# A change to a kernel

A Trainium2 kernel in raw Bass. Each change is traced through the code before it is run; then its result is given, and at the end why.

## The inputs

From the reference program:

~~~python
D_MODEL = 1024
BATCH = 1
SEQ = 256
DEPTH = 2
N_A_LAYERS = DEPTH // 2
N_B_LAYERS = DEPTH - N_A_LAYERS
N_DENSE = (DEPTH + 1) // 2
N_MOE = DEPTH // 2
DN_HEADS = 8
DN_DK = 128
DN_DV = 128
DN_CONV = 4
DN_CHUNK = 64
SW_Q_HEADS = 16
SW_KV_HEADS = 4
SW_HEAD_DIM = 64
SW_WINDOW = 128
SW_BLOCK = 128
D_FF = 2816
N_EXPERTS = 8
TOP_K = 2
D_EXPERT = 2816
DEEP_ALPHA = (2 * DEPTH) ** 0.25
DEEP_BETA = (8 * DEPTH) ** -0.25
LN_EPS = 1e-5
RMS_EPS = 1e-6
kernel_name = "yoco_deltanet_swa_sink_alibi_moe_deepnorm"
_drawn_inputs = setup_inputs
def setup_inputs(seed: int = 0) -> dict:
    key = jax.random.key(seed)
    ks = jax.random.split(key, 20)
    f32 = jnp.float32
    D = D_MODEL
    def nrm(k, shape, scale):
        return jax.random.normal(k, shape, f32) * scale
    dn_in_width = 2 * DN_HEADS * DN_DK + 2 * DN_HEADS * DN_DV + 2 * DN_HEADS
    dt = jnp.exp(jax.random.uniform(ks[3], (N_A_LAYERS, DN_HEADS), f32,
                                    math_log(1e-3), math_log(1e-1)))
    dt_bias = dt + jnp.log(-jnp.expm1(-dt))
    n_kv = SW_KV_HEADS * SW_HEAD_DIM
    w_k = nrm(ks[7], (D, n_kv), D ** -0.5)
    w_v = nrm(ks[8], (D, n_kv), D ** -0.5 * DEEP_BETA)
    return {
        "x": jax.random.normal(ks[0], (BATCH, SEQ, D), f32),
        "dn_w_in": nrm(ks[1], (N_A_LAYERS, D, dn_in_width), D ** -0.5),
        "dn_conv_w": nrm(ks[2], (N_A_LAYERS, DN_CONV, 2 * DN_HEADS * DN_DK + DN_HEADS * DN_DV), DN_CONV ** -0.5),
        "dn_a_log": jnp.log(jax.random.uniform(ks[4], (N_A_LAYERS, DN_HEADS), f32, 1.0, 16.0)),
        "dn_dt_bias": dt_bias,
        "dn_norm_w": 1.0 + nrm(ks[5], (N_A_LAYERS, DN_DV), 0.02),
        "dn_w_out": nrm(ks[6], (N_A_LAYERS, DN_HEADS * DN_DV, D), (DN_HEADS * DN_DV) ** -0.5 * DEEP_BETA),
        "w_kv_shared": jnp.concatenate([w_k, w_v], axis=1),
        "sw_w_q": nrm(ks[9], (N_B_LAYERS, D, SW_Q_HEADS * SW_HEAD_DIM), D ** -0.5),
        "sw_sinks": nrm(ks[10], (N_B_LAYERS, SW_Q_HEADS), 1.0),
        "sw_w_out": nrm(ks[11], (N_B_LAYERS, SW_Q_HEADS * SW_HEAD_DIM, D), (SW_Q_HEADS * SW_HEAD_DIM) ** -0.5 * DEEP_BETA),
        "ffn_w_gu": nrm(ks[12], (N_DENSE, D, 2 * D_FF), D ** -0.5),
        "ffn_w_down": nrm(ks[13], (N_DENSE, D_FF, D), D_FF ** -0.5 * DEEP_BETA),
        "moe_w_router": nrm(ks[14], (N_MOE, D, N_EXPERTS), D ** -0.5),
        "moe_w_gu": nrm(ks[15], (N_MOE, N_EXPERTS, D, 2 * D_EXPERT), D ** -0.5),
        "moe_w_down": nrm(ks[16], (N_MOE, N_EXPERTS, D_EXPERT, D), D_EXPERT ** -0.5 * DEEP_BETA),
        "ln_g": 1.0 + nrm(ks[17], (DEPTH, 2, D), 0.02),
        "ln_b": nrm(ks[18], (DEPTH, 2, D), 0.02),
    }
def setup_inputs(seed=0):
    import zlib
    import numpy as np
    out = dict(_drawn_inputs(seed))
    spreads = {}
    factors = {'dn_norm_w': 8.0, 'sw_sinks': 4.658}
    for name, (base, spread) in spreads.items():
        noise = np.random.default_rng([zlib.crc32(name.encode()), seed]).standard_normal(out[name].shape)
        drawn = base * np.exp(spread * noise) if base else spread * noise
        out[name] = __import__('jax').numpy.asarray(drawn.astype(out[name].dtype))
    for name, factor in factors.items():
        out[name] = (out[name] * factor).astype(out[name].dtype)
    return out
~~~

## The kernel

This version passes the check below. Parts that the changes do not touch are left out, as marked.

~~~python
from contextlib import ExitStack
import concourse.bass as bass
from concourse import mybir
ALU = mybir.AluOpType
ACT = mybir.ActivationFunctionType
AX = mybir.AxisListType
F32 = mybir.dt.float32
F32R = mybir.dt.float32r
U32 = mybir.dt.uint32
I32 = mybir.dt.int32
P = 128
BIG = 1.0e30
# ... lines 13 to 16 left out
def trunk(nc, x_in, w_in, conv_w, a_log, dt_bias, norm_w, w_out, w_kv, w_q, sinks, w_o, w_gu, w_down,
          w_router, moe_gu, moe_down, ln_g, ln_b, out):
    _, T, D = x_in.shape
    NB = T // P
    KD = D // P
# ... lines 22 to 26 left out
    HKV = 4
# ... lines 28 to 52 left out
    with ctx:
# ... lines 54 to 73 left out
        ps = ctx.enter_context(nc.psum_tensor("ps", [P, 8, 512], F32))
# ... lines 75 to 120 left out
        with ExitStack() as a:
            kT2 = sb("kT2", [P, HKV, 2, T], where=a)
            vB = sb("vB", [P, NB, HKV * HD], where=a)
            qT = sb("qT", [P, KD, T], where=a)
# ... lines 125 to 157 left out
        row = sb("row", [P, 6, NB, 1], I32)
# ... lines 159 to 161 left out
        before = sb("before", [P, E, E])
# ... lines 163 to 197 left out
        o_mm, o_sq, o_ms, o_rms, o_done = (sem(f"o_{n}") for n in ("mm", "sq", "ms", "rms", "done"))
# ... lines 199 to 201 left out
        kB_act, kB_dve, vB_here, qB_here = sem("kB_act"), sem("kB_dve"), sem("vB_here"), sem("qB_here")
# ... lines 203 to 242 left out
        def _(sp_):
            def load(j, it, src, view, **dims):
# ... lines 245 to 247 left out
                for half in range(2):
                    if len(dst.shape) == 4:
                        d, s = dst[:, :, half, :], src[:, :, half, :]
                    else:
                        k = slice(half * dst.shape[1] // 2, (half + 1) * dst.shape[1] // 2)
# ... lines 253 to 309 left out
        def _(pool):
# ... lines 311 to 355 left out
            for gr in range(4):
                s = slice(4 * gr, 4 * gr + 4)
# ... lines 358 to 360 left out
            for gr in range(4):
                s = slice(4 * gr, 4 * gr + 4)
# ... lines 363 to 371 left out
            for gr in range(4):
                s = slice(4 * gr, 4 * gr + 4)
# ... lines 374 to 412 left out
            link(pool.memset(kT2[64:128, :, 0, :], 0.0))
            link(pool.memset(kT2[0:64, :, 1, :], 0.0))
# ... lines 415 to 467 left out
        def _(act):
# ... lines 469 to 540 left out
            for gr in range(4):
                s = slice(4 * gr, 4 * gr + 4)
# ... lines 543 to 575 left out
            for q in range(4, 4 * 7):
                s = slice(4 * (q % 4), 4 * (q % 4) + 4)
# ... lines 578 to 639 left out
            for m in range(2):
                copy(kT2[0:64, 2 * m, 0, :], ps[0:64, m, 0:T]).then_inc(kB_act, 1)
                copy(kT2[64:128, 2 * m, 1, :], ps[0:64, m, 0:T]).then_inc(kB_act, 1)
            cut_hi(U_KV + 1 + AHEAD)
            def queries(u):
                used(U_Q + u)
                for m in range(2):
                    copy(qT[:, 2 * u + m, :], ps[:, Q_BANK[u % 2], m * T:(m + 1) * T],
# ... lines 648 to 780 left out
        def _(dve):
# ... lines 782 to 848 left out
            half = slice(0, UNIT // 2), slice(UNIT // 2, UNIT)
# ... lines 850 to 904 left out
            for gr in range(4):
                s = slice(4 * gr, 4 * gr + 4)
# ... lines 907 to 912 left out
            for gr in range(4):
                s = slice(4 * gr, 4 * gr + 4)
# ... lines 915 to 926 left out
            for i in range(8):
                gr, hs = i % 4, slice(4 * (i % 2), 4 * (i % 2) + 4)
# ... lines 929 to 939 left out
            def decayed(gr):
                s = slice(4 * gr, 4 * gr + 4)
# ... lines 942 to 945 left out
            def join(q):
                s = slice(4 * (q % 4), 4 * (q % 4) + 4)
# ... lines 948 to 977 left out
            def mean_square(gr):
                b, hs = gr // 2, slice(4 * (gr % 2), 4 * (gr % 2) + 4)
                dve.wait_ge(o_sq, gr + 1)
                s = slice(4 * gr, 4 * gr + 4)
                dve.scalar_tensor_tensor(out=ms[:, s], in0=ms[:, s], scalar=1.0 / DK, in1=ss[:, 0, hs, b],
                                         op0=ALU.mult, op1=ALU.add).then_inc(o_ms, 1)
            def gated(gr):
                dve.wait_ge(o_rms, gr + 1)
                for i in range(4):
                    n_ = 4 * gr + i
                    h = 4 * (gr % 2) + i
                    last = dve.scalar_tensor_tensor(out=Tm[:, n_, :], in0=ps[:, O_BANK[gr], i * P:(i + 1) * P],
                                                    scalar=fo[:, n_:n_ + 1], in1=zn[:, gr // 2, h * P:(h + 1) * P],
                                                    op0=ALU.mult, op1=ALU.mult)
                last.then_inc(o_done, 1)
            dve.wait_ge(zn_done, 2)
            mean_square(0)
            mean_square(1)
            gated(0)
            gated(1)
            mean_square(2)
            turn(1, (0, 1))
            gated(2)
            mean_square(3)
            gated(3)
            turn(1, (2, 3))
            for u in range(2):
                cut_lo(U_OUT + u + AHEAD)
            norm(0, 0, U_OUT + 3)
            turn(2)
            for u in range(2, 4):
                cut_lo(U_OUT + u + AHEAD)
            def ffn_rest(c):
                dve.wait_ge(ffn_hi, c + 1)
                s = slice(2 * c, 2 * c + 2)
                dve.tensor_tensor(hT_lo[:, s, :], hf[:, c % 2, :].rearrange("p (m t) -> p m t", m=2),
                                  hT_hi[:, s, :].bitcast(F32), ALU.subtract).then_inc(ffn_lo, 1)
            def add_part(c, t):
                dve.wait_ge(ffn_part, 2 * c + t + 1)
                if t == 0 and c >= 1:
                    dve.wait_ge(ffn_silu, c)
                if t == 1 and c >= 1:
                    dve.wait_ge(ffn_act, c)
                bank = 4 * (c % 2) + 2 * t
                dve.tensor_tensor(whole[:, t, :].rearrange("p (m t) -> p m t", m=2), ps[:, bank:bank + 2, 0:T],
                                  part[:, t, :].rearrange("p (m t) -> p m t", m=2), ALU.add).then_inc(ffn_sum, 1)
            for c in range(FC):
                cut_lo(U_GU + 2 * c + AHEAD)
                add_part(c, 0)
                if c >= 1:
                    ffn_rest(c - 1)
                cut_lo(U_GU + 2 * c + 1 + AHEAD)
                add_part(c, 1)
                dve.wait_ge(ffn_sum, 2 * c + 2)
                dve.wait_ge(ffn_silu, c + 1)
                if c >= 2:
                    dve.wait_ge(ffn_lo, c - 1)
                dve.tensor_tensor(hf[:, c % 2, :], whole[:, 1, :], sg[:, c % 2, :], ALU.mult).then_inc(ffn_act, 1)
            ffn_rest(FC - 1)
            for u in range(FC - 2):
                cut_lo(U_DOWN + u + AHEAD)
            norm(1, 4, U_DOWN + FC - 1)
            turn(3)
            for u in range(FC - 2, FC):
                cut_lo(U_DOWN + u + AHEAD)
            cut_lo(U_KV + AHEAD)
            used(U_KV)
            for m in range(2):
                dve.tensor_copy(kT2[0:64, 2 * m + 1, 0, :], ps[64:128, m, 0:T]).then_inc(kB_dve, 1)
                dve.tensor_copy(kT2[64:128, 2 * m + 1, 1, :], ps[64:128, m, 0:T]).then_inc(kB_dve, 1)
            cut_lo(U_KV + 1 + AHEAD)
            used(U_KV + 1)
            dve.tensor_copy(vB[:, :, :], ps[:, 6:8, 0:HKV * HD]).then_inc(vB_here, 1)
            dve.wait_ge(sink_here, 16)
            dve.wait_ge(consts, 4)
            def scores(gi):
                st = gi % 2
                dve.wait_ge(sc_mm, gi + 1)
                if gi >= 3:
                    dve.wait_ge(pt_mm, 3 * (gi - 2))
                for i in range(GQ):
                    slope = 2.0 ** (-8.0 * (GQ * gi + i + 1) / HQ)
# ... lines 1060 to 1066 stand in the diff
                link(dve.tensor_reduce(smax[:, st, 0, :], sS[:, gi % 3, :, 0:P], AX.X, ALU.max))
                step(dve.tensor_reduce(smax[:, st, 1, :], sS[:, gi % 3, :, P:3 * P], AX.X, ALU.max))
                skb = sk[:, GQ * gi:GQ * gi + GQ].unsqueeze(1).to_broadcast([P, NB, GQ])
                step(dve.tensor_tensor(smax[:, st, :, :], smax[:, st, :, :], skb, ALU.max))
                link(dve.tensor_scalar(nmax[:, st, :, :], smax[:, st, :, :], -1.0, None, ALU.mult))
                dve.tensor_tensor(ske[:, st, :, :], skb, smax[:, st, :, :], ALU.subtract).then_inc(sc_max, 1)
            def probs(gi):
                st = gi % 2
                dve.wait_ge(sc_exp, gi + 1)
                step(dve.tensor_tensor(ssum[:, st, :, :], ssum[:, st, :, :], ske[:, st, :, :], ALU.add))
                step(dve.reciprocal(sinv[:, st, :, :], ssum[:, st, :, :]))
                dve.tensor_tensor(sS[:, gi % 3, :, 0:P], sS[:, gi % 3, :, 0:P], over(sinv[:, st, 0, :]), ALU.mult)
                dve.tensor_tensor(sS[:, gi % 3, :, P:3 * P], sS[:, gi % 3, :, P:3 * P], over(sinv[:, st, 1, :], 2 * P),
                                  ALU.mult).then_inc(sc_prob, 1)
            def attended(gi):
                dve.wait_ge(pv_hi, gi + 1)
                s = slice(2 * gi, 2 * gi + 2)
                dve.tensor_tensor(oT_lo[:, s, :], ps[:, 6, :].rearrange("p (k t) -> p k t", k=2),
                                  oT_hi[:, s, :].bitcast(F32), ALU.subtract).then_inc(pv_lo, 1)
            cut_lo(U_Q + 0 + AHEAD)
            scores(0)
            cut_lo(U_Q + 1 + AHEAD)
            scores(1)
            probs(0)
            cut_lo(U_Q + 2 + AHEAD)
            scores(2)
            probs(1)
            attended(0)
            scores(3)
            probs(2)
            attended(1)
            probs(3)
            attended(2)
            cut_lo(U_Q + 3 + AHEAD)
            cut_lo(U_O + 0 + AHEAD)
            attended(3)
            cut_lo(U_O + 1 + AHEAD)
            norm(2, 0, U_O + 3)
            dve.wait_ge(turned, 20)
            dve.tensor_copy(xT_part(xTf, 3), ps[:, 7, :].rearrange("p (k t) -> p k t", k=4)).then_inc(xT_dve, 1)
            each = [P, NB, E]
            square = [P, NB * E, E]
            other = lgs[:, :, :].unsqueeze(2).to_broadcast([P, NB, E, E])
            own = lgs[:, :, :].unsqueeze(3).to_broadcast([P, NB, E, E])
            def by_block(t):
                return t.rearrange("p (b e) f -> p b e f", b=NB)
            dve.wait_ge(consts, 3)
            dve.wait_ge(lg_mm, 2)
            step(dve.tensor_copy(lgs[:, :, :], ps[:, 4, 0:NB * E].rearrange("p (b e) -> p b e", b=NB)))
            link(dve.tensor_tensor(by_block(tied[:, :, :]), other, own, ALU.is_equal))
            link(dve.tensor_tensor(by_block(beaten[:, :, 0:E]), other, own, ALU.is_gt))
            settle()
            step(dve.tensor_tensor(by_block(beaten[:, :, E:2 * E]), by_block(tied[:, :, :]),
                                   before[:, :, :].unsqueeze(1).to_broadcast([P, NB, E, E]), ALU.mult))
            step(dve.tensor_reduce(rank[:, :, :], by_block(beaten[:, :, :]), AX.X, ALU.add))
            dve.tensor_scalar(sel[:, :, :], rank[:, :, :], 2.0, None, ALU.is_lt).then_inc(sel_here, 1)
            dve.wait_ge(sel_here, 1)
            dve.wait_ge(pos_mm, 1)
            step(dve.tensor_tensor(place[:, :, :], ps[:, 5, 0:NB * E].rearrange("p (b e) -> p b e", b=NB), sel[:, :, :], ALU.mult))
            for b in range(NB):
                last = dve.tensor_scalar(oneh[:, b, :], iota[:, :], place[:, b, 0:1], None, ALU.is_equal)
            last.then_inc(oneh_here, 1)
            cut_lo(U_O + 2 + AHEAD)
            def route():
                for i in range(2):
                    link(dve.tensor_scalar(pick[:, i, :, :], rank[:, :, :], float(i), None, ALU.is_equal))
                where = rowno[:, 0, :].rearrange("p (b e) -> p b e", b=NB)
                link(dve.tensor_tensor(where, place[:, :, :], first_row[:, :].unsqueeze(1).to_broadcast(each), ALU.add))
                link(dve.tensor_tensor(stored[:, 0, :, :], place[:, :, :], last_place[:, :].unsqueeze(1).to_broadcast(each), ALU.is_le))
                link(dve.tensor_scalar(stored[:, 1, :, :], place[:, :, :], float(P), None, ALU.is_gt))
                settle()
                step(dve.tensor_tensor(rowno[:, 1:3, :], stored[:, :, :, :].rearrange("p q b e -> p q (b e)"),
                                       rowno[:, 0:1, :].to_broadcast([P, 2, NB * E]), ALU.mult))
                link(dve.tensor_tensor(prow[:, :, :, :].rearrange("p (q i) b e -> p q i (b e)", i=2),
                                       pick[:, :, :, :].rearrange("p i b e -> p i (b e)").unsqueeze(1).to_broadcast([P, 3, 2, NB * E]),
                                       rowno[:, :, :].unsqueeze(2).to_broadcast([P, 3, 2, NB * E]), ALU.mult))
                for i in range(2):
                    link(dve.tensor_tensor(top[:, i, :, :], pick[:, i, :, :], lgs[:, :, :], ALU.mult))
                dve.wait_ge(pos_mm, 2)
                link(dve.tensor_reduce(cmax[:, :], ps[:, 4, 2 * E:3 * E], AX.X, ALU.max))
# ... lines 1147 to 1238 left out
            def add_spread(n_, b, i):
                dve.wait_ge(spread, n_)
                c = slice(512 * i, 512 * i + 512)
# ... lines 1242 to 1262 left out
        def _(pe):
            def mm(dst, lhsT, rhs, start, stop):
                return pe.matmul(dst, lhsT, rhs, start=start, stop=stop)
# ... lines 1266 to 1286 left out
            def to_channels(j, banks, turned_now=None, halves_of=range(2)):
# ... lines 1288 to 1291 left out
                for m in halves_of:
                    dst = banks[m]
                    c = slice(m * P, m * P + P)
# ... lines 1295 to 1306 left out
            def to_tokens(units, k0, nk, first, final, dsts, a_hi, a_lo, norm_follows=False, need=None):
                width = dsts[0][0].shape[1]
                for b in range(NB):
                    t = slice(b * P, b * P + P)
# ... lines 1311 to 1406 left out
            for gr in range(4):
# ... lines 1408 to 1413 left out
                t = slice(P * (gr // 2), P * (gr // 2) + P)
# ... lines 1415 to 1431 left out
            def second(q):
# ... lines 1433 to 1435 left out
                for i in range(4):
                    n_ = 4 * (q % 4) + i
                    c = slice(i * P, (i + 1) * P)
# ... lines 1439 to 1452 left out
            pe.wait_ge(kscaled, 2)
            def group(bank, products, s):
                for i in range(4):
                    for n_, (lhsT, rhs) in enumerate(products(i)):
                        last = mm(ps[:, bank, i * P:(i + 1) * P], lhsT, rhs, n_ == 0, n_ == len(products(i)) - 1)
                last.then_inc(s, 1)
            for hh in range(2):
                group(hh, lambda i: [(Nm[:, 4 * hh + i, :], vb[:, 0, 4 * hh + i, :])], scan_mm)
            for hh in range(2):
                group(2 + hh, lambda i: [(kt[:, 1, 4 * hh + i, :], Nm[:, H + 4 * hh + i, :])], scan_mm)
            for hh in range(2):
                pe.wait_ge(scan_ev, hh + 1)
                group(4 + hh, lambda i: [(kt[:, 0, 4 * hh + i, :], vb[:, 0, 4 * hh + i, :])], scan_mm)
            for hh in range(2):
                group(6 + hh, lambda i: [(DT[:, 4 * hh + i, :], vb[:, 0, 4 * hh + i, :])], o_mm)
            for hh in range(2):
                pe.wait_ge(scan_ev, 4 + hh + 1)
                group(hh, lambda i: [(Nm[:, H + 4 * hh + i, :], vb[:, 1, 4 * hh + i, :]),
                                     (W_[:, 4 * hh + i, :], S_[:, 4 * hh + i, :])], scan_mm)
            def turn_out(groups):
                turn(1, lambda b, k: Tm[:, b * H + k, :], lambda s: pe.wait_ge(o_done, s + 1), groups)
            for hh in range(2):
                pe.wait_ge(scan_ev, 6 + hh + 1)
                pe.wait_ge(qg_here, 1)
                group(2 + hh, lambda i: [(conv[:, 4 * hh + i, P:T], S_[:, 4 * hh + i, :]),
                                         (DT[:, H + 4 * hh + i, :], vb[:, 1, 4 * hh + i, :])], o_mm)
                if hh == 0:
                    turn_out((0, 1))
            def project_out_block(u, b):
                ready(U_OUT + u)
                w_hi = slot(hi, U_OUT + u).rearrange("p (k n) -> p k n", k=2)
                w_lo = slot(lo, U_OUT + u).rearrange("p (k n) -> p k n", k=2)
                t = slice(b * P, b * P + P)
                for kk in range(2):
                    k = 2 * u + kk
                    for n_, (a, w) in enumerate(((out_hi, w_hi), (out_hi, w_lo), (out_lo, w_hi))):
                        for i in range(2):
                            last = mm(ps[:, 2 * b + i, :], a[:, k, t], w[:, kk, i * 512:(i + 1) * 512], k == 0 and n_ == 0, False)
                if b == NB - 1:
                    last.then_inc(unit_used, 1)
            pe.wait_ge(turn_lo, 4 + 2)
            project_out_block(0, 0)
            turn_out((2, 3))
            project_out_block(1, 0)
            turned_in(1)
            project_out_block(0, 1)
            project_out_block(1, 1)
            to_tokens([U_OUT + 2, U_OUT + 3], 4, 2, False, True, halves(0), out_hi, out_lo, True)
            turn_x(2, 1)
            def both_parts(j, bank, turned_now):
                ready(j)
                w_hi = slot(hi, j).rearrange("p (k n) -> p k n", k=KD)
                w_lo = slot(lo, j).rearrange("p (k n) -> p k n", k=KD)
                for m in range(2):
                    c = slice(m * P, m * P + P)
                    for k in range(KD):
                        if m == 0 and k % 4 == 0 and turned_now is not None:
                            pe.wait_ge(turn_lo, 4 * turned_now + 3 + k // 4)
                        mm(ps[:, bank + m, :], w_hi[:, k, c], xT_both[:, k, :, :].rearrange("p q t -> p (q t)"), k == 0, False)
                        last = mm(ps[:, bank + m, 0:T], w_lo[:, k, c], xT_hi[:, k, :], False, k == KD - 1)
                last.then_inc(unit_used, 1)
            for c in range(FC):
                if c >= 2:
                    pe.wait_ge(ffn_act, c - 1)
                for t in range(2):
                    both_parts(U_GU + 2 * c + t, 4 * (c % 2) + 2 * t, 2 if (c, t) == (0, 0) else None)
            pe.wait_ge(ffn_act, FC - 1)
            for u in range(FC - 2):
                pe.wait_ge(ffn_lo, u + 1)
                to_tokens([U_DOWN + u], 2 * u, 2, u == 0, False, halves(4), hT_hi, hT_lo)
            pe.wait_ge(ffn_lo, FC)
            to_tokens([U_DOWN + FC - 2, U_DOWN + FC - 1], 2 * (FC - 2), 2, False, True, halves(4), hT_hi, hT_lo, True)
            turn_x(3, 2)
            to_channels(U_KV, [ps[:, m, 0:T] for m in range(2)], 3)
            to_tokens([U_KV + 1], 0, KD, True, True, [[ps[:, 6 + b, 0:HKV * HD]] for b in range(NB)], xT_hi, xT_lo)
            def queries(gi, halves_of=range(2)):
                if gi >= 2:
                    pe.wait_ge(qB_here, 2 * gi - 2)
                to_channels(U_Q + gi, [ps[:, Q_BANK[gi % 2], m * T:(m + 1) * T] for m in range(2)], None, halves_of)
            def scores(gi, heads=range(GQ)):
# ... lines 1533 to 1543 stand in the diff
                if r == 0:
                    pe.wait_ge(sc_prob, gi + 1)
                n_ = 3 * gi + r
                if n_ >= 2:
                    pe.wait_ge(pt_taken, n_ - 1)
                for q in range(4):
                    i, c = (q, 0) if r == 0 else (2 * r - 2 + q // 2, 1 + q % 2)
                    last = pe.transpose(ps[:, 4 + n_ % 2, q * P:(q + 1) * P], sS[:, gi % 3, i, c * P:(c + 1) * P], ident[:, :])
                last.then_inc(pt_mm, 1)
            def values(gi, r):
                pe.wait_ge(pt_taken, 3 * gi + r + 1)
                if gi and r == 0:
                    pe.wait_ge(pv_lo, gi)
                v = slice(gi * HD, (gi + 1) * HD)
                for i in range(GQ) if r == 0 else (2 * r - 2, 2 * r - 1):
                    o = 64 * (i % 2)
                    c = (i // 2) * T
                    if r == 0:
                        mm(ps[o:o + 64, 6, c:c + P], vB[:, 0, v], pT[:, i, :], True, True)
                    else:
                        mm(ps[o:o + 64, 6, c + P:c + T], vB[:, 0, v], pT[:, 4 + 2 * i, :], True, False)
                        last = mm(ps[o:o + 64, 6, c + P:c + T], vB[:, 1, v], pT[:, 5 + 2 * i, :], False, True)
                if r == 2:
                    last.then_inc(pv_mm, 1)
            def middle(gi):
                values(gi, 0)
                turn_probs(gi, 2)
                values(gi, 1)
            def begin(gi):
                turn_probs(gi, 0)
                turn_probs(gi, 1)
            def project_out(u, b, kk):
                if (b, kk) == (0, 0):
                    pe.wait_ge(pv_lo, u + 1)
                    ready(U_O + u)
                w_hi = slot(hi, U_O + u).rearrange("p (k n) -> p k n", k=2)
                w_lo = slot(lo, U_O + u).rearrange("p (k n) -> p k n", k=2)
                t = slice(b * P, b * P + P)
                k = 2 * u + kk
                for n_, (a, w) in enumerate(((oT_hi, w_hi), (oT_hi, w_lo), (oT_lo, w_hi))):
                    for i in range(2):
                        last = mm(ps[:, 2 * b + i, :], a[:, k, t], w[:, kk, i * 512:(i + 1) * 512], k == 0 and n_ == 0, False)
                if (b, kk) == (1, 1):
                    last.then_inc(unit_used, 1)
            pe.wait_ge(kB_act, 4)
            pe.wait_ge(kB_dve, 4)
            queries(0)
            queries(1, (0,))
            pe.wait_ge(vB_here, 1)
            pe.wait_ge(consts, 4)
            scores(0)
            queries(1, (1,))
            queries(2, (0,))
            scores(1)
            queries(2, (1,))
            queries(3, (0,))
            scores(2)
            begin(0)
            queries(3, (1,))
            middle(0)
            scores(3, (0, 1))
            values(0, 2)
            scores(3, (2, 3))
            begin(1)
            pe.wait_ge(qB_here, 8)
            project_out(0, 0, 0)
            middle(1)
            project_out(0, 0, 1)
            values(1, 2)
            pe.wait_ge(sc_bias, 4)
            project_out(0, 1, 0)
            begin(2)
            project_out(0, 1, 1)
            middle(2)
            project_out(1, 0, 0)
            values(2, 2)
            project_out(1, 0, 1)
            begin(3)
            project_out(1, 1, 0)
            middle(3)
# ... lines 1624 to 1667 left out
            def experts(p):
# ... lines 1669 to 1689 left out
                def turn_of(it, final):
                    for b in range(2):
                        s = E * p + b + 2 * it
                        for l in range(PER_E):
# ... lines 1694 to 1717 left out
                            else:
# ... lines 1719 to 1725 left out
                                if p == 0 and final and b == 1 and l == PER_E - 1:
                                    last_unit(w_hi, w_lo)
                                    continue
# ... lines 1729 to 1775 left out
~~~

## The check

Each version is built for the chip and then run in the instruction-level simulator with its race detector on. The run must end, and the outputs must be finite and agree with the reference within bounds. A version can fail by a data race, a semaphore race, a deadlock, NaN or inf, wrong values, a read of memory that it has not written, or a refusal by the build. The simulator fills memory that was never written with NaN and refuses most reads of bytes that still belong to an earlier tile. The race detector takes semaphore waits and drains, with what follows from them, as order. Queue order serves between TensorE's matmuls and transposes, except in the row-tile case below; on another engine it does not order a compute instruction's write after an earlier compute instruction's read, whatever the distance. It also counts as data races, when nothing orders them, two engines on one PSUM bank and 32-partition quadrant, reads included; two matmuls from different row tiles of one tiling mode into one bank and quadrant; and two Pool instructions in which different Q7 cores both read or both write the same 16 partitions, the cores being counted from each operand's start partition. A wait on an engine's compute instruction covers its earlier compute instructions. Most reads of SBUF or PSUM bytes last written under another tensor's name are refused, padding included.

## Change 1, to the kernel above

~~~diff
--- before.py
+++ after.py
@@ -1060,7 +1060,7 @@
                     dve.scalar_tensor_tensor(out=sS[:, gi % 3, i, 0:P], in0=dist[:, 0:P], scalar=-slope,
                                              in1=ps[:, 7, i * P:(i + 1) * P], op0=ALU.mult, op1=ALU.add)
                     last = dve.scalar_tensor_tensor(out=sS[:, gi % 3, i, P:3 * P], in0=dist[:, P:3 * P], scalar=-slope,
-                                                    in1=ps[:, 2 + i // 2, (i % 2) * T:(i % 2) * T + T],
+                                                    in1=ps[:, 2 + i % 2, (i // 2) * T:(i // 2) * T + T],
                                                     op0=ALU.mult, op1=ALU.add)
                 last.then_inc(sc_bias, 1)
                 dve.wait_ge(sc_bias, gi + 1)
@@ -1533,11 +1533,16 @@
                 pe.wait_ge(qB_here, 2 * gi + 2)
                 if gi:
                     pe.wait_ge(sc_bias, gi)
-                for i in heads:
-                    q = qT[:, 2 * gi + i // 2, :]
-                    k = kT2[:, gi, i % 2, :]
-                    mm(ps[:, 7, i * P:(i + 1) * P], q[:, 0:P], k[:, 0:P], True, True)
-                    last = mm(ps[:, 2 + i // 2, (i % 2) * T:(i % 2) * T + T], q[:, P:T], k, True, True)
+                for i, b in ((0, 0), (1, 1), (0, 1), (1, 0), (2, 1), (3, 0), (3, 1), (2, 0)):
+                    if i not in heads:
+                        continue
+                    r = slice(64 * (i % 2), 64 * (i % 2) + 64)
+                    q = qT[r, 2 * gi + i // 2, b * P:(b + 1) * P]
+                    k = kT2[r, gi, i % 2, :]
+                    if b == 0:
+                        last = mm(ps[:, 7, i * P:(i + 1) * P], q, k[:, 0:P], True, True)
+                    else:
+                        last = mm(ps[:, 2 + i % 2, (i // 2) * T:(i // 2) * T + T], q, k, True, True)
                 if GQ - 1 in heads:
                     last.then_inc(sc_mm, 1)
             def turn_probs(gi, r):
~~~

### Trace

1. The diff, hunk by hunk.
 - DVE `scores(gi)`: the `in1` of the wide operation moves from bank `2 + i // 2`, column `(i % 2) * T`, to bank `2 + i % 2`, column `(i // 2) * T`. The bank 7 read and `sc_bias` are kept.
 - PE `scores(gi, heads)`: the loop over `heads` becomes a fixed list of eight (head, block) pairs filtered by `heads`. `qT` and `kT2` are cut to 64 partitions by `r`. The wide products go to banks 2 and 3 by the new mapping, the narrow ones to bank 7. `sc_mm` is still incremented on `last`.

2. Do writer and reader of banks 2 and 3 agree? With T = 256, the writer uses head 0 → bank 2, columns 0:256; head 1 → bank 3, 0:256; head 2 → bank 2, 256:512; head 3 → bank 3, 256:512. The DVE reads `ps[:, 2 + i % 2, (i // 2) * T:(i // 2) * T + T]`, the same four regions. Each is 1 KiB of a 2 KiB bank, so no output crosses a bank. The mapping closes.

3. Are the products the same? Formerly all 128 partitions were contracted, with `kT2[64:128, :, 0, :]` and `kT2[0:64, :, 1, :]` set to zero. For even heads the new `r` is 0:64 with key half 0, written by `copy(kT2[0:64, 2 * m, 0, :], ...)` and the DVE's `kT2[0:64, 2 * m + 1, 0, :]`. For odd heads `r` is 64:128 with half 1, written by the matching copies. Only zero products are dropped. For gi = 0, i = 1, `qT[64:128, 0, 128:256]` meets `kT2[64:128, 0, 1, :]`, both starting at partition 64. Block 0 uses keys 0:128 and block 1 all 256, as before. Shapes are lhsT [64, 128], rhs [64, 128] or [64, 256], output 128 partitions. Values close.

4. Are the 64-partition operands legal and filled? Start partitions 0 and 64 are row tile starts; the Trainium skill's TensorE page puts the row tile where `lhsT` and `rhs` start, with 0/32/64/96 allowed. The output starts at partition 0 and takes all columns. `pe.wait_ge(kB_act, 4)` and `pe.wait_ge(kB_dve, 4)` cover all eight key copies. `pe.wait_ge(qB_here, 2 * gi + 2)` asks for 2, 4, 6, 8 at gi = 0..3 and stays in place. No new unwritten read appears.

5. Does the filter keep the semaphore count? With all heads, eight products are issued and `last` is (2,0). For gi = 3 there are two calls: heads (0,1) issue (0,0), (1,1), (0,1), (1,0), with no increment because `GQ - 1 in heads` is false; heads (2,3) issue (2,1), (3,0), (3,1), (2,0) and increment once. So `sc_mm` ends at 4, and the DVE waits for 1, 2, 3, 4. The increment hangs on head 2 rather than head 3, but it is on the last issued matmul, and a wait on an instruction covers the earlier ones. No deadlock.

6. Do engines meet in banks 2, 3 or 7? For gi ≥ 1 the PE waits `sc_bias >= gi` before writing, so the DVE reads of group gi − 1 are finished. The DVE reads group gi only after `sc_mm >= gi + 1`. `project_out(0, 1, 0)` first writes bank 2 after `pe.wait_ge(sc_bias, 4)`. At the first trip `vB_here >= 1` covers the value copy from banks 6 and 7. Swapping heads between banks 2 and 3 opens nothing, as both were already held for the whole group.

7. Does `start=True` now destroy a product? Each score region has one matmul with start and stop both true. A later start in the same bank clears bits and leaves data. Nothing accumulates afterwards, so the changed sequence of starts is harmless.

8. Now the row tiles. Even heads use rows 0:64, odd heads rows 64:128; call these R0 and R64. Both have 64 rows and 128 columns, one tiling mode. For gi = 0 the issue is:
 - (0,0): R0 → bank 7, columns 0:128
 - (1,1): R64 → bank 3
 - (0,1): R0 → bank 2
 - (1,0): R64 → bank 7, columns 128:256
 - (2,1): R0 → bank 2
 - (3,0): R64 → bank 7, columns 384:512
 - (3,1): R64 → bank 3
 - (2,0): R0 → bank 7, columns 256:384

 Bank 2 gets only R0 and bank 3 only R64, so the remapping separates those. Bank 7 gets both: heads 0 and 2 from R0, heads 1 and 3 from R64, over all four quadrants.

9. Does anything order (0,0) before (1,0)? Between them stand (1,1) and (0,1), with no `wait_ge`, drain or semaphore. Disjoint columns do not help: the Trainium skill's PSUM page says two TensorE writes from different row tiles of one mode into one bank and quadrant raise a collision, and that software must synchronise them. The check says the same, and says queue order does not serve across row tiles.

10. Could the interleaving close it? (0,1) follows (0,0) on R0, so those two are ordered by the queue. The link from (0,1) on R0 to (1,0) on R64 is again across row tiles. The TensorE page describes matmuls of different row tiles running concurrently while starting and ending in program order. From that one can argue that (1,0) cannot start until (0,1) has started behind (0,0), so the bank 7 writes may be spaced apart on the chip. The detector as stated accepts waits and drains, but not queue order between two matmuls from different row tiles of one tiling mode into one bank and quadrant, so this spacing gives it no order.

11. Middle and last trips. At gi = 1 the pairs (1,0) R64 and (2,0) R0, and (3,0) R64 and (2,0) R0, meet in bank 7 in the same way. At gi = 3 the split call still has (0,0) against (1,0), and (3,0) against (2,0) with only (3,1) between. Across groups `sc_bias` orders bank 7. The fault therefore lies inside each group and is met at gi = 0.

12. Did the old code have this exposure? Its operands covered all 128 partitions, using the zeroed half of `kT2`, so every score matmul used the whole row extent. The exposure comes with `r`.

13. Weighing: mapping, values, counts and cross-engine order close. What remains is bank 7 receiving R0 and R64 writes in each group with no semaphore between them, first (0,0) against (1,0). It does not depend on the data. The forecast is a data race reported as a PSUM conflict; the doubt is whether the detector credits the spacing of step 10.

Verdict before the run: it fails with a data race (chance of passing: 30 in 100).

### Result

The version failed with a data race.

~~~text
PsumBankConflict: PSUM bank conflict (core 0): PE WRITE(ps) and the earlier PE WRITE(ps) both use PSUM bank 7, partitions 0-31, and nothing orders them: the earlier instruction is PE instruction #2436 and engine PE is only synchronized with PE instructions through #2411. PSUM collision: two Tensor Engine matmuls from different row tiles (stationary operands at SBUF partitions 0 and 64, tiling mode 64x128) write the same PSUM bank quadrant (partitions 0-127 and 0-127) without ordering. The PE array runs different row tiles of one tiling mode concurrently; on trn2 this is NRT error 1004 (PSUM_COLLISION) at 4 or more fp32 columns per matmul and silently wrong sums at 1-2 columns.
Prior Instruction I-9816 :  PE Matmult wait:S[qB_here]>=2 out=[dt.float32@ps_set+3584:[[4096, 128], [1, 128]]] in=[dt.float32@kT2_set:[[2048, 64], [1, 128]], dt.float32@qT_set:[[2048, 64], [1, 128]]] start_tensor_calc=True stop_tensor_calc=True tile_size=(64, 128) tile_position=(0, 0) 
Current Instruction I-9819 :  PE Matmult out=[dt.float32@ps_set+3712:[[4096, 128], [1, 128]]] in=[dt.float32@kT2_set+131328:[[2048, 64], [1, 128]], dt.float32@qT_set+131072:[[2048, 64], [1, 128]]] start_tensor_calc=True stop_tensor_calc=True tile_size=(64, 128) tile_position=(64, 0) 
~~~

## Trying a fix

Steps 8 and 9 found it: prior I-9816 is head 0, block 0 at tile_position (0, 0), and current I-9819 is head 1, block 0 at (64, 0); both write bank 7. The slice `r` on block 0 is the fault, since bank 7 holds all four heads; only banks 2 and 3 hold one row tile each.

~~~diff
--- before.py
+++ after.py
@@ -1534,8 +1534,8 @@
                 if gi:
                     pe.wait_ge(sc_bias, gi)
-                for i, b in ((0, 0), (1, 1), (0, 1), (1, 0), (2, 1), (3, 0), (3, 1), (2, 0)):
+                for i, b in ((0, 0), (1, 1), (0, 1), (1, 0), (2, 1), (3, 1), (3, 0), (2, 0)):
                     if i not in heads:
                         continue
-                    r = slice(64 * (i % 2), 64 * (i % 2) + 64)
+                    r = slice(64 * (i % 2), 64 * (i % 2) + 64) if b else slice(0, P)
                     q = qT[r, 2 * gi + i // 2, b * P:(b + 1) * P]
                     k = kT2[r, gi, i % 2, :]
~~~

Every bank 7 product now spans all rows, so no two row tiles meet there; the zeroed halves of `kT2`, covered by `consts`, keep its values. Banks 2 and 3 still take one 64-row tile each, and swapping (3, 0) with (3, 1) keeps each wide pair adjacent. Counts stay, with `sc_mm` on (2, 0). The remaining risk is a conflict between 64-row and 128-row matmuls, but they share no bank within a group and `sc_bias` orders later uses. Chance of passing: 92 in 100.

The patched version passed the check.

The run confirms that block 0 over all rows ends the bank 7 conflict; the patched version was not run on a chip. This cures the fault, since no matmul on the row tile at 64 writes bank 7 any longer. It gives up row tiling for four of the eight products of a group. That `consts` covers the zeroed halves of `kT2` rests on left-out lines. The swap of (3, 0) with (3, 1) makes (2, 1) and (3, 1) adjacent, which they were not before; it leaves the reported pair as it was and was not tested alone.

## Why change 1 failed

The rule that decides the case is in the check and on the PSUM page of the Trainium skill: matmuls from different row tiles of one tiling mode may not write one bank and quadrant unsynchronised. Before the change no such pair existed, because every score matmul contracted all 128 partitions against the zeroed halves of `kT2`.

The PSUM page measures such collisions as error 1004 on trn2 at 4 or more columns, so a chip is exposed wherever the two writes overlap in time; this kernel was not run there, and whether the matmuls between them would keep them apart is not shown.

The trace in hindsight. The forecast was right, and step 9 decided it. Step 8's list of tiles and banks recounts correctly, and step 12 names what protected the old code. The result settles step 10's doubt: two intervening matmuls, one on each row tile, gave the detector no order.

Step 11 holds too: (1,0) on R64 and (2,0) on R0 also write bank 7 with no order between them, though (3,0) on R64 stands between them there. The neighbouring cross-tile pairs in bank 7 are (0,0) with (1,0), and (3,0) with (2,0). The patched version removes both, since all four narrow products use the full rows.

To carry over. When matmul operands are cut to part of the partitions so that heads fall on different row tiles, list the row tile and PSUM bank of every output, including those the change did not remap, and require that no bank and quadrant takes two row tiles of one tiling mode without a semaphore wait or a drain that orders them; disjoint columns and other matmuls in between give no order.
